# A change to a kernel

A Trainium2 kernel in raw Bass. Each change is traced through the code before it is run; then its result is given, and at the end why.

## The inputs

From the reference program:

~~~python
D_MODEL = 1024
BATCH = 1
SEQ = 512
DEPTH = 1
D_BRANCH = 512
N_BRANCHES = 3
EPS = 1e-6
GMLP_CHUNK = 128
GMLP_GROUPS = 4
GMLP_GDIM = D_BRANCH // GMLP_GROUPS
GLA_HEADS = 4
GLA_DK = D_BRANCH // 2 // GLA_HEADS
GLA_DV = D_BRANCH // GLA_HEADS
GLA_GATE_RANK = 16
GLA_GATE_TAU = 16.0
GLA_CHUNK = 64
DSA_HEADS = 4
DSA_HDIM = D_BRANCH // DSA_HEADS
DSA_IDX_HEADS = 4
DSA_IDX_DIM = 64
DSA_QBLOCK = 128
DSA_TOPK_MAX = 256
N_BUCKETS = 32
MAX_DISTANCE = 128
N_GROUPS = 4
EXPERTS_PER_GROUP = 4
N_EXPERTS = N_GROUPS * EXPERTS_PER_GROUP
D_EXPERT = 256
TOPK_IN_GROUP = 2
IN_SIZES = (
    D_BRANCH, D_BRANCH,
    GLA_HEADS * GLA_DK, GLA_HEADS * GLA_DK,
    GLA_HEADS * GLA_DV, GLA_HEADS * GLA_DV,
    GLA_GATE_RANK,
    DSA_HEADS * DSA_HDIM, DSA_HEADS * DSA_HDIM, DSA_HEADS * DSA_HDIM,
    DSA_IDX_HEADS * DSA_IDX_DIM, DSA_IDX_DIM, DSA_IDX_HEADS,
    N_BRANCHES * D_MODEL,
)
N_IN = sum(IN_SIZES)
MIX_WIDTH = D_MODEL
HEAD_DIM = 64
NSA_HEADS = 8
CONV_K = 3
def setup_inputs(seed=0):
    out = dict(first_inputs(seed))
    for name, value in second_inputs(seed + 1).items():
        if name != "x":
            out[name + "_2"] = value
    return out
def setup_inputs(seed=0):
    import zlib
    import numpy as np
    out = dict(_drawn_inputs(seed))
    spreads = {}
    factors = {'gmlp_ln_g': 5.03,
     'gmlp_ln_b': 32.152,
     'gmlp_b_s': 3.288,
     'gla_b_gate': 6.562,
     'gla_norm_g': 3.509,
     'dsa_qnorm_g': 8.0,
     'dsa_knorm_g': 8.0,
     'rel_bias': 2.714,
     'b_branch_gate': 4.902,
     'b_group': 49.258,
     'b_router': 55.357}
    for name, (base, spread) in spreads.items():
        noise = np.random.default_rng([zlib.crc32(name.encode()), seed]).standard_normal(out[name].shape)
        drawn = base * np.exp(spread * noise) if base else spread * noise
        out[name] = __import__('jax').numpy.asarray(drawn.astype(out[name].dtype))
    for name, factor in factors.items():
        out[name] = (out[name] * factor).astype(out[name].dtype)
    return out
~~~

## The kernel

This version passes the check below. Parts that the changes do not touch are left out, as marked.

~~~python
from contextlib import ExitStack
import numpy as np
import concourse.bass as bass
from concourse import mybir
from concourse.alu_op_type import AluOpType as ALU
ACT = mybir.ActivationFunctionType
F32 = mybir.dt.float32
F32R = mybir.dt.float32r
U32 = mybir.dt.uint32
I32 = mybir.dt.int32
AX = mybir.AxisListType
P = 128
S = 512
ST = S // P
D = 1024
KD = D // P
NEG = -1e30
NOT_ADMITTED = -3e38
PIECE = 16
RAW_SLOTS = 3
SPLIT_SLOTS = 2
PARTS = 4
PART = PIECE // PARTS
BANKS = 6
# ... lines 25 to 30 left out
EXPERTS, EPG = 16, 4
# ... lines 32 to 36 left out
def offsets(sizes):
    at, out = 0, {}
# ... lines 39 to 44 left out
CON, NCONST = offsets(CONST)
# ... lines 46 to 48 left out
STREAM = ([(f"mod{n}", 2) for n in range(4)]
# ... lines 50 to 56 left out
NPIECES = sum(n for _, n in STREAM)
KIND = []
for _name, _n in STREAM:
    for _ in range(_n):
        KIND.append("mod" if _name.startswith("mod") else "split")
MOE_AT = sum(n for name, n in STREAM[:[name for name, _ in STREAM].index("moe0")])
MOE_SPLIT = KIND[:MOE_AT].count("split")
MOE_PIECES = 12
TASK_BLOCKS = (2, 1, 1, 1, 2)
TASKS = len(TASK_BLOCKS)
LAST = TASKS - 1
TASK_SLOT = (0, 2, 3, 4, 5)
TASK_COL = (0, 2 * P, 3 * P, 2 * P, 0)
SLOT_BLOCKS = 7
SLOTS = SLOT_BLOCKS * P
KEPT = 5 * P
MOE_LOADS = TASKS * MOE_PIECES
KIND = KIND[:MOE_AT] + ["split"] * MOE_LOADS + KIND[MOE_AT + 4 * MOE_PIECES:]
# ... lines 75 to 87 stand in the diff
for _i, _kind in enumerate(KIND):
    if _kind == "split":
        _task = moe_task(_i)
        SPLIT_BY.append([])
# ... lines 92 to 98 left out
def build(nc, stream, xT, memT, cols_d, rows_d, const_d, wsT, gate2_d, relT, onehot, router_d,
          cw1_d, cw2_d, peT, out):
    ctx = ExitStack()
    with ctx:
        sems = {}
        def sem(name):
            if name not in sems:
                sems[name] = ctx.enter_context(nc.semaphore("s_" + name))
            return sems[name]
        def sb(name, shape, dt=F32):
            return ctx.enter_context(nc.sbuf_tensor("b_" + name, shape, dt))
        raw = sb("raw", [P, RAW_SLOTS, PIECE * P])
        whi = sb("whi", [P, SPLIT_SLOTS, PIECE * P], F32R)
        wlo = sb("wlo", [P, SPLIT_SLOTS, PIECE * P], F32R)
        hhi = sb("hhi", [P, KD, S], F32R)
        hlo = sb("hlo", [P, KD, S], F32R)
        ahi = sb("ahi", [P, KD, S], F32R)
        alo = sb("alo", [P, KD, S], F32R)
        X = sb("x", [P, KD, S])
        Y = sb("y", [P, KD, S])
# ... lines 119 to 126 left out
        slot_token = sb("slot_token", [P, SLOT_BLOCKS], U32)
        kept_at = sb("kept_at", [P, ST], U32)
        ARENA = 11264
        arena = sb("arena", [P, ARENA])
        ps = ctx.enter_context(nc.psum_tensor("ps", [P, BANKS + 2, 512], F32))
        h2_d = nc.dram_tensor("h2_tokens", (S, D), F32, kind="Internal").ap()
        w_d = nc.dram_tensor("expert_weights", (S, EPG), F32, kind="Internal").ap()
        y_d = nc.dram_tensor("slot_outputs", (KEPT + 1, D), F32, kind="Internal").ap()
# ... lines 135 to 137 left out
        def ar(off, n):
            assert off + n <= ARENA, (off, n)
            return arena[:, off:off + n]
        def tiles(ap, n):
            return ap.rearrange("p (a n) -> p a n", a=n)
        Xf = X[:, :, :].rearrange("p k s -> p (k s)")
        Yf = Y[:, :, :].rearrange("p k s -> p (k s)")
        ident = con[:, CON["ident"]:CON["ident"] + P]
# ... lines 146 to 209 left out
        gate2 = [ar(5760 + 512 * m, 512) for m in range(4)]
        gate3 = [ar(8192 + 512 * m, 512) for m in range(4)]
# ... lines 212 to 221 stand in the diff
        slot_w = small[:, 0:4 * SLOT_BLOCKS].rearrange("p (b n) -> p b n", b=SLOT_BLOCKS)
        last_id = small[:, 28:30]
# ... lines 224 to 232 left out
        ranked16 = scol[:, 100:116].rearrange("p (a n) -> p a n", a=ST)
        zeros = scol[:, 116:124]
# ... lines 235 to 244 stand in the diff
            return slice((2 + b) * P, (3 + b) * P)
        rstd_tok = small[:, 416:420]
# ... lines 247 to 253 left out
        cw1 = tiles(ar(3072, 4096), 2)
        chid = ar(8192, 128)
        cw2 = ar(8320, 128)
        pe_acc = ar(8448, 256)
        pe_s = small[:, 432:448]
# ... lines 259 to 286 left out
        marks = [0]
        bank_groups = {"main": list(range(BANKS)), "out": [BANKS, BANKS + 1], "side": [], "logits": [], "turned": []}
        turn = {group: 0 for group in bank_groups}
        released_by = {}
# ... lines 291 to 296 stand in the diff
        here = {"piece": -1, "tile": PIECE}
        def mark(ins, *keys):
            marks[0] += 1
            ins.then_inc(sem("matmuls_done"), 1)
            for k in keys:
                done[k] = marks[0]
        jobs1 = [("dsa", T, h, T + 1, (T + 1) * P) for T in range(ST) for h in range(4)]
        units2 = []
        for T in reversed(range(ST)):
# ... lines 306 to 322 left out
        last_job = {"dsa": {job[1]: i for i, job in enumerate(jobs1)}}
        TLAG = 3
# ... lines 325 to 349 stand in the diff
                b = bank_groups[group][turn[group] % len(bank_groups[group])]
                turn[group] += 1
                for one in (b, b + 1):
                    if one in released_by:
                        pe.wait_ge(sem(released_by[one][0]), released_by[one][1])
# ... lines 355 to 363 left out
            def split_part(part):
                name, n = SPLIT_BY[here["piece"]][part]
                pe.wait_ge(sem(name), n)
            def weight_tile():
# ... lines 368 to 372 left out
                n, slot = here["tile"], here["piece"] % SPLIT_SLOTS
                here["tile"] += 1
                return slot, n * P
            def piece_over(ins, *keys):
                mark(ins, *keys)
                piece_end.append(marks[0])
            def three(o, ahi_, alo_, bhi_, blo_, start, stop):
                pe.matmul(o, ahi_, bhi_, start=start, stop=False)
                pe.matmul(o, ahi_, blo_, start=False, stop=False)
                return pe.matmul(o, alo_, bhi_, start=False, stop=stop)
            def linear(key, outs, nk, hi, lo, k0, frees, split_key=None, n=S, ready=0):
                outs = list(outs)
                if split_key and 2 * nk == PIECE:
                    here["piece"] += 1
                    slot = here["piece"] % SPLIT_SLOTS
# ... lines 388 to 755 left out
            def slots_filled(key, blocks, times):
                pe.wait_ge(sem("in_slot"), times)
# ... lines 758 to 765 left out
            share_banks(main=[0, 1, 2, 3], turned=[4, 5], side=[6, 7])
            def next_piece():
                here["piece"] += 1
                return here["piece"] % SPLIT_SLOTS
            def slots_turned(t, qs=range(4)):
# ... lines 771 to 778 stand in the diff
                        for b in blocks:
                            c = (k % 2) * 2 * P + b * P
                            ins = pe.transpose(o[:, c:c + P], slot_rows[TASK_SLOT[t] + b][:, k * P:(k + 1) * P], ident)
                    mark(ins, ("slot_h", t, q))
            def act_turned(t, e):
                nb = TASK_BLOCKS[t]
                pe.wait_ge(sem("slot_act"), acts_by(t, e))
                o = open_bank(("act", t, e), "act_lo", "turned")
# ... lines 787 to 796 stand in the diff
                mark(ins, ("y", d))
            def spread_tile(d):
                blocks = range(TASK_BLOCKS[LAST])
                pe.wait_ge(sem("token_of"), TASK_BLOCKS[LAST])
                pe.wait_ge(sem("out_lo"), TASK_BLOCKS[LAST] * (d // 4 + 1))
                o = open_bank(("spread", d), "spread_added", "side")
                for b in blocks:
                    token_of = ahi[:, 0:4, token_cols(b)]
# ... lines 805 to 859 stand in the diff
                          spread_tile, added=True)
# ... lines 861 to 870 left out
            pe.wait_ge(sem("comp_in"), 16 * 3)
            pe.wait_ge(sem("pe_sum"), 2)
# ... lines 873 to 884 left out
            def conv_steps(upto):
                while conv_at[0] < upto:
# ... lines 887 to 890 left out
                    slot, c = weight_tile()
                    ins = three(conv_out[0], whi[:, slot, c:c + P], wlo[:, slot, c:c + P], hhi[:, k, :], hlo[:, k, :],
                                k == 0, k == KD - 1)
                    keys = [("conv", m)] if k == KD - 1 else []
# ... lines 895 to 1058 left out
        def bank(key, w=512):
            return ps[:, bank_of[key], 0:w]
        def finished(eng, key):
            eng.wait_ge(sem("matmuls_done"), done[key])
        PRODUCED = ("h1", "ya", "yb", "merged", "conv", "nsa", "mem")
        SIZE = {k: (list(SPLITS.values()) + [NSPLITS])[n + 1] - SPLITS[k] for n, k in enumerate(SPLITS)}
        UNSPLIT, at = {}, 0
# ... lines 1066 to 1070 left out
        def _(act):
# ... lines 1072 to 1074 left out
            def log_exp_table():
                if table[0] is None:
                    nc.scalar.preload_act_table_set("natural_log_exp_and_others")
                    table[0] = "log_exp"
            def run(ins, name, wait=False):
                count[name] = count.get(name, 0) + 1
                ins.then_inc(sem(name), 1)
                if wait:
                    act.wait_ge(sem(name), count[name])
# ... lines 1084 to 1127 left out
            def evacuate(key, dst, name, func=ACT.Copy, scale=1.0, bias=0.0, w=512, src=None):
                finished(act, key)
                src = bank(key, w) if src is None else src
                if func != ACT.Copy:
                    table[0] = None
                run(nc.scalar.activation(dst, src, func, scale=scale, bias=bias), name)
# ... lines 1134 to 1279 left out
            def pair_attention(units, name, out_of, after=None):
                log_exp_table()
                for i in range(len(units) + ULAG + 1):
# ... lines 1283 to 1292 left out
                    if i < len(units):
                        kind, T, _, nt, w = units[i]
# ... lines 1295 to 1336 left out
            for T in range(ST):
                for half in range(2):
                    if T == 0 and half == 0:
                        act.wait_ge(sem("h2_rstd_read"), 2)
                    evacuate(("h2_tok", T, half), h2_tok[:, T, half * 512:(half + 1) * 512], "h2_tok",
# ... lines 1342 to 1357 stand in the diff
                nb = TASK_BLOCKS[t]
                for k in (2 * q + i for q in qs for i in range(2)):
# ... lines 1360 to 1364 left out
            def act_hi(t, e):
                nb = TASK_BLOCKS[t]
                finished(act, ("act", t, e))
# ... lines 1368 to 1397 stand in the diff
            slot_hi(0)
            act.wait_ge(sem("combined"), 1)
            act.dma_start(w_d.rearrange("(a p) n -> p a n", p=P), small[:, 512:528].rearrange("p (a n) -> p a n", a=ST))\
# ... lines 1401 to 1436 stand in the diff
                square_for("sum_n0", k, X[:, k, :])
            rstd_of("sum_n0", D)
# ... lines 1439 to 1559 left out
        def _(dve):
            count = {}
            def run(ins, name="step", wait=True):
                count[name] = count.get(name, 0) + 1
                ins.then_inc(sem("dve_" + name if name == "step" else name), 1)
                if wait:
                    dve.wait_ge(sem("dve_" + name if name == "step" else name), count[name])
# ... lines 1567 to 1753 left out
            def index(T):
                w = (T + 1) * P
                sc = selmask[T]
                for h in range(4):
                    finished(dve, ("idx", T, h))
                    dst = sc if h == 0 else work[:, 0:w]
                    run(V.tensor_scalar(dst, bank(("idx", T, h), w), 0.0, iwt[:, T, h:h + 1], ALU.max, ALU.mult),
                        "index_read")
                    if h:
                        run(V.tensor_tensor(sc, sc, work[:, 0:w], ALU.add))
                run(V.tensor_tensor(sc[:, T * P:w], sc[:, T * P:w], noadm, ALU.add))
# ... lines 1765 to 1997 left out
            def slot_lo(t, qs=range(4)):
                nb = TASK_BLOCKS[t]
                cols_ = slice(TASK_COL[t], TASK_COL[t] + nb * P)
                for k in (2 * q + i for q in qs for i in range(2)):
                    c = (k % 2) * 2 * P
                    dve.wait_ge(sem("slot_hi"), KD * SLOT_ORDER.index(t) + (k | 1) + 1)
                    run(V.scalar_tensor_tensor(hlo[:, k, cols_], bank(("slot_h", t, k // 2))[:, c:c + nb * P],
                                               mod[:, 24 + k:25 + k], hhi[:, k, cols_].bitcast(F32),
                                               op0=ALU.add, op1=ALU.subtract), "slot_lo")
# ... lines 2007 to 2018 stand in the diff
                    else:
                        dve.wait_ge(sem("w_gathered"), 16 * (SLOT_BLOCKS - TASK_BLOCKS[0]))
# ... lines 2021 to 2028 stand in the diff
                    dve.wait_ge(sem("out_hi"), TASK_BLOCKS[LAST] * h + b + 1)
                    at_ = slot_cols(LAST, b)
                    run(V.tensor_tensor(hlo[:, 4 * h:4 * h + 4, at_], tiles(bank(("slot_out", LAST, h, b)), 4),
                                        hhi[:, 4 * h:4 * h + 4, at_].bitcast(F32), ALU.subtract), "out_lo")
            def tokens_of():
                for t in (2, 3):
                    finished(dve, ("slot_out", t, 1, 0))
                for b in range(TASK_BLOCKS[LAST]):
                    run(V.tensor_scalar(ahi[:, 0:4, token_cols(b)], tiles(count_up[:, 0:S], 4),
                                        last_id[:, b:b + 1], None, ALU.is_equal), "token_of")
            def added(key, d, name):
                finished(dve, key)
                run(V.scalar_tensor_tensor(X[:, d, :], bank(key), mod[:, 40 + d:41 + d], X[:, d, :],
                                           op0=ALU.mult, op1=ALU.add), name)
# ... lines 2043 to 2099 stand in the diff
                    n0_split(k - 1)
            n0_split(KD - 1)
# ... lines 2102 to 2138 left out
            def nsa_bias(unit, lg, pb):
# ... lines 2140 to 2151 left out
                dve.wait_ge(sem("dve_step"), count["step"])
# ... lines 2153 to 2158 left out
            def pair_attention(units, name, bias_of=None, gate_of=None, after=None):
# ... lines 2160 to 2165 left out
                for i in range(len(units) + 1):
# ... lines 2167 to 2200 left out
                    if i:
                        dve.wait_ge(sem("dve_step"), count["step"])
# ... lines 2203 to 2295 left out
        def _(pool):
            n, own = 0, 0
            def rows_gathered(t):
# ... lines 2299 to 2305 stand in the diff
                        slot_w[:, b, :], None, w_d,
                        bass.IndirectOffsetOnAxis(ap=slot_token[:, b:b + 1], axis=0)).then_inc(sem("w_gathered" if t else "first_w"), 16)
            def outputs_gathered():
                pool.wait_ge(sem("y_out"), 16 * 6)
                pool.wait_ge(sem("matmuls_done"), done["slot_h", LAST, 3])
# ... lines 2311 to 2317 stand in the diff
                r, s = i % RAW_SLOTS, n % SPLIT_SLOTS
                task = moe_task(i)
                if task == (0, 0):
                    pool.wait_ge(sem("slot_token"), 1)
                    pool.wait_ge(sem("h2_out"), 16 * ST)
                    rows_gathered(0)
                if not task:
                    pool.wait_ge(sem(f"raw_in{r}"), 16 * (i // RAW_SLOTS + 1))
                    if n >= SPLIT_SLOTS:
                        pool.wait_ge(sem("matmuls_done"), piece_end[n - SPLIT_SLOTS])
                for part in range(PARTS):
# ... lines 2329 to 2336 left out
                    else:
                        pool.wait_ge(sem("moe_hi"), PARTS * (n - MOE_SPLIT) + part + 1)
# ... lines 2339 to 2360 stand in the diff
            sp.dma_start(cols[:, :], cols_d).then_inc(sem("cols_in"), 16)
            used = {"mod": 0, "split": 0}
# ... lines 2363 to 2369 left out
            for i, kind in enumerate(KIND):
# ... lines 2371 to 2373 left out
                if i == 3 * RAW_SLOTS + 2:
                    sp.dma_start(Yf[0:33, 2048:2060], relT).then_inc(sem("tables_in"), 16)
                    sp.dma_start(Yf[0:33, 2060:2060 + VEC], onehot).then_inc(sem("tables_in"), 16)
# ... lines 2377 to 2386 left out
                if i == MOE_AT:
                    sp.wait_ge(sem("ranked"), 1)
                    at = []
                if MOE_AT <= i < MOE_AT + TASKS:
                    t = i - MOE_AT
# ... lines 2392 to 2398 stand in the diff
                    sp.wait_ge(sem("fg_read"), 1)
                    sp.dma_start(gain_row, rows_d[NROW:NROW + D].partition_broadcast(P)).then_inc(sem("gain_in"), 16)
                start = 0
                if i == MOE_AT:
                    start = PART * P
                    sp.dma_start(raw[:, i % RAW_SLOTS, 0:start], source[:, 0:start]).then_inc(sem("raw_first"), 16)
# ... lines 2405 to 2420 left out
def constants():
# ... lines 2422 to 2439 left out
    for name, a in row.items():
        at = CON["route"] + ROUTE[name]
        c[:, at:at + len(a)] = a
    at = CON["route"] + ROUTE["token"]
# ... lines 2444 to 2488 left out
    keys = moving_rows(np.concatenate([kc, vc, ks, kw], 1))
# ... lines 2490 to 2501 left out
    at = 0
# ... lines 2503 to 2513 left out
    stream = all_tiles.reshape(NPIECES, PIECE, P, P).transpose(0, 2, 1, 3).reshape(NPIECES, P, PIECE * P)
# ... lines 2515 to 2540 left out
def kernel(**inputs):
# ... lines 2542 to 2546 left out
    for name in _ORDER:
        a = np.ascontiguousarray(laid[name])
        arrays[f"in_{name}"] = a
        args.append(nc.dram_tensor(f"in_{name}", a.shape, mybir.dt.from_np(a.dtype), kind="ExternalInput").ap())
    args.append(nc.dram_tensor("out_0", (P, KD, S), F32, kind="ExternalOutput").ap())
# ... lines 2552 to 2555 left out
~~~

## The check

Each version is built for the chip and then run in the instruction-level simulator with its race detector on. The run must end, and the outputs must be finite and agree with the reference within bounds. A version can fail by a data race, a semaphore race, a deadlock, NaN or inf, wrong values, a read of memory that it has not written, or a refusal by the build. The simulator fills memory that was never written with NaN and refuses most reads of bytes that still belong to an earlier tile. The race detector takes semaphore waits and drains, with what follows from them, as order. Queue order serves between TensorE's matmuls and transposes, except in the row-tile case below; on another engine it does not order a compute instruction's write after an earlier compute instruction's read, whatever the distance. It also counts as data races, when nothing orders them, two engines on one PSUM bank and 32-partition quadrant, reads included; two matmuls from different row tiles of one tiling mode into one bank and quadrant; and two Pool instructions in which different Q7 cores both read or both write the same 16 partitions, the cores being counted from each operand's start partition. A wait on an engine's compute instruction covers its earlier compute instructions. Most reads of SBUF or PSUM bytes last written under another tensor's name are refused, padding included.

## Change 1, to the kernel above

~~~diff
--- before.py
+++ after.py
@@ -75,13 +75,26 @@
 NLOADS = len(KIND)
 ROUTE, NROUTE = offsets({"rank": 4, "tie": 4, "first": 4, "token": 4, "task": 5, "task3": 5, "task4": 5,
                          "base": 4, "base4": 4, "bounds": 2, "over": 4, "move": 4, "move3": 4, "move4": 4})
+PAIR_TASKS, SINGLE_TASKS = (0, LAST), (1, 2, 3)
+BEFORE = {1: None, 2: 1, 3: 2, 0: None, LAST: 0}
+GAPS = {n: 3 if n in (5, 9, 13, 17) else 2 for n in range(3, 19)}
+ORDER = []
+PAIR_AT = {}
+_singles = [(t, j) for t in SINGLE_TASKS for j in range(MOE_PIECES)]
+for _n, _piece in enumerate((t, j) for t in PAIR_TASKS for j in range(MOE_PIECES)):
+    PAIR_AT[_piece] = _n
+    ORDER.append(_piece)
+    for _ in range(GAPS.get(_n, 0)):
+        ORDER.append(_singles.pop(0))
+assert not _singles and len(ORDER) == MOE_LOADS
+ACTS = [(t, j // 2) for t, j in ORDER if j < 2 * EPG and j % 2]
+STAGES = [(t, (j - 2 * EPG) // 2) for t, j in ORDER if j >= 2 * EPG and j % 2 and t < LAST]
+ACT_BEHIND = {ORDER[p + 1]: (t, j // 2) for p, (t, j) in enumerate(ORDER) if j < 2 * EPG and j % 2}
 def moe_task(i):
-    return divmod(i - MOE_AT, MOE_PIECES) if MOE_AT <= i < MOE_AT + MOE_LOADS else None
-def moe_piece(j):
-    return {9: 10, 10: 9}.get(j, j)
+    return ORDER[i - MOE_AT] if MOE_AT <= i < MOE_AT + MOE_LOADS else None
 def lo_on_vector(t, j):
     if TASK_BLOCKS[t] == 1:
-        return () if j % 3 == 2 else tuple(range(PARTS))
+        return (0, 2, 3) if j % 2 else (0, 2)
     return () if (t, j) in ((0, 0), (0, 1)) else (PARTS - 1,)
 SPLIT_BY = []
 _own = {"weights_split": 0, "dve_split": 0}
@@ -212,10 +225,12 @@
         sil = [ar(512, 512), ar(1024, 512)]
         acts = [ar(1024, 512), ar(1536, 512)]
         slot_sil = [ar(2048, 512), ar(2560, 512)]
+        single_acts = [ar(10752, 256), ar(11008, 256)]
+        single_sil = [ar(10240, 256), ar(10496, 256)]
         h2f = tiles(ar(3072, 4096), KD)
         h2_tok = tiles(Yf[:, :], ST)
         y_tok = tiles(Yf[:, :], ST)
-        y_stage = tiles(Yf[:, 0:2 * D], 2)
+        y_stage = [Yf[:, 0:D], Yf[:, D:2 * D], ar(8704, D)]
         slot_rows = [ar(3072 + D * b, D) for b in range(5)] + [Yf[:, 2 * D:3 * D], Yf[:, 3 * D:4 * D]]
         in_slot = alo[:, 0:7, :].rearrange("p k s -> p (k s)").rearrange("p (a n) -> p a n", a=ST)
         count_up = ar(0, SLOTS)
@@ -235,10 +250,10 @@
         def route(name, n=4):
             at_ = CON["route"] + ROUTE[name]
             return con[:, at_:at_ + n]
-        def sil_of(e):
-            return tiles(slot_sil[e % 2], 2)
-        def act_of(e):
-            return tiles(acts[e % 2], 2)
+        def sil_of(t, e):
+            return tiles(slot_sil[e % 2], 2) if TASK_BLOCKS[t] == 2 else tiles(single_sil[e % 2], 1)
+        def act_of(t, e):
+            return tiles(acts[e % 2], 2) if TASK_BLOCKS[t] == 2 else tiles(single_acts[e % 2], 1)
         def slot_cols(t, b):
             return slice(TASK_COL[t] + b * P, TASK_COL[t] + (b + 1) * P)
         def token_cols(b):
@@ -291,6 +306,7 @@
         bank_of = {}
         handed = {}
         piece_end = []
+        part_end = []
         squares = []
         square_base = {}
         adds = [0]
@@ -325,25 +341,28 @@
         def heads(ap):
             return ap[:, :, 0:P].rearrange("p g (j n) -> p g j n", j=4)[:, :, :, 0:NCMP]
         def acts_by(t, e):
-            return EPG * sum(TASK_BLOCKS[:t]) + TASK_BLOCKS[t] * (e + 1)
+            return sum(TASK_BLOCKS[u] for u, _ in ACTS[:ACTS.index((t, e)) + 1])
         RSTDS_BY_H2 = 1 + 4 + 8 + 1
         def staged_by(t, h):
-            return 2 * sum(TASK_BLOCKS[:t]) + TASK_BLOCKS[t] * (h + 1)
+            return sum(TASK_BLOCKS[u] for u, _ in STAGES[:STAGES.index((t, h)) + 1])
         RSTDS_BY_N0 = 1 + 4 + 8 + 1 + 1
-        TURNED_BEHIND = {(0, 5): (1, (0, 1)), (0, 6): (1, (2, 3)), (0, 7): (2, (0, 1)), (0, 8): (2, (2, 3)),
-                         (0, 9): (4, (0, 1)), (0, 10): (4, (2, 3)), (1, 8): (3, (0, 1)), (1, 9): (3, (2, 3))}
-        Y_BEHIND = {5: (0, 1), 7: (2, 3), 8: (4, 5), 9: (6, 7)}
+        TURNED_BEHIND = {(0, 1): (1, (0, 1)), (0, 2): (1, (2,)), (0, 3): (1, (3,)),
+                         (1, 1): (2, (0,)), (1, 3): (2, (1,)), (1, 5): (2, (2,)), (1, 7): (2, (3,)),
+                         (1, 10): (4, (0,)), (1, 11): (4, (1,)), (2, 1): (4, (2,)), (2, 3): (4, (3,)),
+                         (2, 5): (3, (0,)), (2, 7): (3, (1,)), (2, 9): (3, (2,)), (2, 11): (3, (3,))}
+        Y_BEHIND = {9: (0, 1), 10: (2, 3, 4), 11: (5, 6, 7)}
         SLOT_ORDER = [0, 1, 2, 4, 3]
         block = ctx.enter_context(nc.Block())
         @block.tensor
         def _(pe):
-            def open_bank(key, frees, group="main", times=1):
+            def open_bank(key, frees, group="main", times=1, by=None):
                 b = bank_groups[group][turn[group] % len(bank_groups[group])]
                 turn[group] += 1
                 if b in released_by:
                     pe.wait_ge(sem(released_by[b][0]), released_by[b][1])
-                handed[frees] = handed.get(frees, 0) + times
-                released_by[b] = frees, handed[frees]
+                if by is None:
+                    by = handed[frees] = handed.get(frees, 0) + times
+                released_by[b] = frees, by
                 bank_of[key] = b
                 return ps[:, b, :]
             def open_pair(key, frees, group, times=1):
@@ -771,8 +790,10 @@
                 blocks = range(TASK_BLOCKS[t])
                 if t == 0:
                     pe.wait_ge(sem("first_gathered"), 16 * TASK_BLOCKS[0])
+                elif t == 1:
+                    pe.wait_ge(sem("single_gathered"), 16)
                 else:
-                    pe.wait_ge(sem("rows_gathered"), 16 * (SLOT_BLOCKS - TASK_BLOCKS[0]))
+                    pe.wait_ge(sem("rows_gathered"), 16 * (SLOT_BLOCKS - TASK_SLOT[2]))
                 for q in qs:
                     o = open_bank(("slot_h", t, q), "slot_lo", "turned", 2)
                     for k in (2 * q, 2 * q + 1):
@@ -787,10 +808,10 @@
                 for i in range(2):
                     for b in range(nb):
                         ins = pe.transpose(o[:, (i * nb + b) * P:(i * nb + b + 1) * P],
-                                           act_of(e)[:, b, i * P:(i + 1) * P], ident)
+                                           act_of(t, e)[:, b, i * P:(i + 1) * P], ident)
                 mark(ins, ("act", t, e))
             def y_turned(d):
-                pe.wait_ge(sem("y_gathered"), 16 * ST)
+                pe.wait_ge(sem("single_gathered"), 16 * (1 + ST))
                 o = open_bank(("y", d), "spread_added", "side")
                 for T in range(ST):
                     ins = pe.transpose(o[:, T * P:(T + 1) * P], y_tok[:, T, d * P:(d + 1) * P], ident)
@@ -805,55 +826,64 @@
                     pe.matmul(o, hhi[:, d, slot_cols(LAST, b)], token_of, start=b == 0, stop=False)
                     ins = pe.matmul(o, hlo[:, d, slot_cols(LAST, b)], token_of, start=False, stop=b == blocks[-1])
                 mark(ins, ("spread", d))
-            def beside(t, j):
+            def gate_up(t, j):
+                blocks = range(TASK_BLOCKS[t])
+                e, half = divmod(j, 2)
+                slot = next_piece()
+                if half == 0:
+                    for b in blocks:
+                        open_bank(("slot_gu", t, e, b), "slot_act", by=acts_by(t, e) - blocks[-1] + b)
+                for n in range(PARTS):
+                    k = 4 * half + n
+                    split_part(n)
+                    if e == 0:
+                        pe.wait_ge(sem("slot_lo"), KD * SLOT_ORDER.index(t) + k + 1)
+                    for b in blocks:
+                        ins = three(ps[:, bank_of["slot_gu", t, e, b], :], hhi[:, k, slot_cols(t, b)], hlo[:, k, slot_cols(t, b)],
+                                    whi[:, slot, n * 512:(n + 1) * 512], wlo[:, slot, n * 512:(n + 1) * 512],
+                                    k == 0, k == KD - 1)
+                        if k == KD - 1 and b < blocks[-1]:
+                            mark(ins, ("slot_gu", t, e, b))
+                    part_over(ins, n, *([("slot_gu", t, e, blocks[-1])] if k == KD - 1 else []))
+            def down_rows(t, j):
+                blocks = range(TASK_BLOCKS[t])
+                h, third = divmod(j - 2 * EPG, 2)
+                slot = next_piece()
+                if third == 0:
+                    for b in blocks:
+                        if t == LAST:
+                            open_bank(("slot_out", t, h, b), "out_lo")
+                        else:
+                            open_bank(("slot_out", t, h, b), "y_staged", by=staged_by(t, h) - blocks[-1] + b)
+                for m in range(PARTS):
+                    f = 4 * third + m
+                    split_part(m)
+                    pe.wait_ge(sem("act_lo"), ACTS.index((t, f // 2)) + 1)
+                    for b in blocks:
+                        ins = three(ps[:, bank_of["slot_out", t, h, b], :], ahi[:, f, slot_cols(t, b)], alo[:, f, slot_cols(t, b)],
+                                    whi[:, slot, m * 512:(m + 1) * 512], wlo[:, slot, m * 512:(m + 1) * 512],
+                                    f == 0, f == KD - 1)
+                        if f == KD - 1 and b < blocks[-1]:
+                            mark(ins, ("slot_out", t, h, b))
+                    part_over(ins, m, *([("slot_out", t, h, blocks[-1])] if f == KD - 1 else []))
+            def part_over(ins, n, *keys):
+                mark(ins, *keys)
+                part_end.append(marks[0])
+                if n == PARTS - 1:
+                    piece_end.append(marks[0])
+            slots_turned(0)
+            for t, j in ORDER:
+                if j < 2 * EPG:
+                    gate_up(t, j)
+                else:
+                    down_rows(t, j)
+                if (t, j) in ACT_BEHIND:
+                    act_turned(*ACT_BEHIND[t, j])
                 if (t, j) in TURNED_BEHIND:
                     slots_turned(*TURNED_BEHIND[t, j])
-                if t == LAST and j in Y_BEHIND:
-                    for d in Y_BEHIND[j]:
+                if t == LAST:
+                    for d in Y_BEHIND.get(j, ()):
                         y_turned(d)
-            slots_turned(0)
-            for t in range(TASKS):
-                blocks = range(TASK_BLOCKS[t])
-                for e in range(EPG):
-                    for half in range(2):
-                        slot = next_piece()
-                        if half == 0:
-                            o = [open_bank(("slot_gu", t, e, b), "slot_act") for b in blocks]
-                        for n in range(4):
-                            k = 4 * half + n
-                            split_part(n)
-                            if e == 0:
-                                pe.wait_ge(sem("slot_lo"), KD * SLOT_ORDER.index(t) + k + 1)
-                            for b in blocks:
-                                ins = three(o[b], hhi[:, k, slot_cols(t, b)], hlo[:, k, slot_cols(t, b)],
-                                            whi[:, slot, n * 512:(n + 1) * 512], wlo[:, slot, n * 512:(n + 1) * 512],
-                                            k == 0, k == KD - 1)
-                                if k == KD - 1 and b < blocks[-1]:
-                                    mark(ins, ("slot_gu", t, e, b))
-                        piece_over(ins, *([("slot_gu", t, e, blocks[-1])] if half else []))
-                        if half == 0 and e:
-                            act_turned(t, e - 1)
-                        beside(t, 2 * e + half)
-                o = {}
-                for n, (third, h) in enumerate(((0, 0), (0, 1), (1, 0), (1, 1))):
-                    slot = next_piece()
-                    if third == 0:
-                        for b in blocks:
-                            o[h, b] = open_bank(("slot_out", t, h, b), "out_lo" if t == LAST else "y_staged")
-                    for m in range(4):
-                        f = 4 * third + m
-                        split_part(m)
-                        pe.wait_ge(sem("act_lo"), EPG * t + f // 2 + 1)
-                        for b in blocks:
-                            ins = three(o[h, b], ahi[:, f, slot_cols(t, b)], alo[:, f, slot_cols(t, b)],
-                                        whi[:, slot, m * 512:(m + 1) * 512], wlo[:, slot, m * 512:(m + 1) * 512],
-                                        f == 0, f == KD - 1)
-                            if f == KD - 1 and b < blocks[-1]:
-                                mark(ins, ("slot_out", t, h, b))
-                    piece_over(ins, *([("slot_out", t, h, blocks[-1])] if third else []))
-                    if n == 0:
-                        act_turned(t, EPG - 1)
-                    beside(t, 2 * EPG + n)
             share_banks(main=[0, 1, 2, 3, 4], side=[5, 6, 7])
             linear_summed([(("kcvc", 0), "kcvc_read"), (("kcvc", 1), "kcvc_read"),
                            (("kskw", 0), "kskw_read"), (("kskw", 1), "kskw_read")], by_rows, hhi, hlo, "n0", "sum_n0",
@@ -1342,16 +1372,19 @@
                              scale=tok_rstd[:, T:T + 1])
                 act.wait_ge(sem("h2_tok"), 2 * T + 2)
                 act.dma_start(h2_d[T * P:(T + 1) * P, :], h2_tok[:, T, :]).then_inc(sem("h2_out"), 16)
-            def weight_hi(t, j):
-                i, n = MOE_AT + MOE_PIECES * t + j, MOE_SPLIT + MOE_PIECES * t + j
+            def weight_hi(p):
+                i, n = MOE_AT + p, MOE_SPLIT + p
                 if i == MOE_AT:
                     act.wait_ge(sem("raw_first"), 16)
                 else:
                     act.wait_ge(sem(f"raw_in{i % RAW_SLOTS}"), 16 * (i // RAW_SLOTS + 1))
-                act.wait_ge(sem("matmuls_done"), piece_end[n - SPLIT_SLOTS])
+                if p < SPLIT_SLOTS:
+                    act.wait_ge(sem("matmuls_done"), piece_end[n - SPLIT_SLOTS])
                 for part in range(PARTS):
                     if i == MOE_AT and part == 1:
                         act.wait_ge(sem(f"raw_in{i % RAW_SLOTS}"), 16 * (i // RAW_SLOTS + 1))
+                    if p >= SPLIT_SLOTS:
+                        act.wait_ge(sem("matmuls_done"), part_end[PARTS * (p - SPLIT_SLOTS) + part])
                     c = slice(part * PART * P, (part + 1) * PART * P)
                     run(nc.scalar.activation(whi[:, n % SPLIT_SLOTS, c], raw[:, i % RAW_SLOTS, c], ACT.Copy), "moe_hi")
             def slot_hi(t, qs=range(4)):
@@ -1368,30 +1401,30 @@
                 src = tiles(bank(("act", t, e), 2 * nb * P), 2)
                 run(nc.scalar.activation(ahi[:, 2 * e:2 * e + 2, TASK_COL[t]:TASK_COL[t] + nb * P], src, ACT.Copy), "act_hi")
             def slot_silu(t, e):
-                if t or e >= 2:
-                    act.wait_ge(sem("slot_act"), acts_by(t, e - 2) if e >= 2 else acts_by(t - 1, e + 2))
+                if e >= 2 or BEFORE[t] is not None:
+                    act.wait_ge(sem("slot_act"), acts_by(t, e - 2) if e >= 2 else acts_by(BEFORE[t], e + 2))
                 for b in range(TASK_BLOCKS[t]):
                     finished(act, ("slot_gu", t, e, b))
-                    run(nc.scalar.activation(sil_of(e)[:, b, :], bank(("slot_gu", t, e, b), 256), ACT.Silu), "slot_silu")
+                    run(nc.scalar.activation(sil_of(t, e)[:, b, :], bank(("slot_gu", t, e, b), 256), ACT.Silu), "slot_silu")
             def out_hi(h):
                 for b in range(TASK_BLOCKS[LAST]):
                     finished(act, ("slot_out", LAST, h, b))
                     run(nc.scalar.activation(hhi[:, 4 * h:4 * h + 4, slot_cols(LAST, b)],
                                              tiles(bank(("slot_out", LAST, h, b)), 4), ACT.Copy), "out_hi")
             def stage_of(t, b):
-                return b if TASK_BLOCKS[t] == 2 else (t + 1) % 2
+                return y_stage[{0: b, 1: 2, 2: 2, 3: 0}[t]]
             def staged(t, h):
-                if t and h == 0:
+                if t > 1 and h == 0:
                     act.wait_ge(sem("y_out"), 16 * (1 + TASK_SLOT[t]))
                 for b in range(TASK_BLOCKS[t]):
-                    evacuate(("slot_out", t, h, b), y_stage[:, stage_of(t, b), h * 512:(h + 1) * 512], "y_staged")
+                    evacuate(("slot_out", t, h, b), stage_of(t, b)[:, h * 512:(h + 1) * 512], "y_staged")
                 if h:
                     act.wait_ge(sem("y_staged"), staged_by(t, 1))
                     for b in range(TASK_BLOCKS[t]):
                         at_ = (TASK_SLOT[t] + b) * P
-                        act.dma_start(y_d[at_:at_ + P, :], y_stage[:, stage_of(t, b), :]).then_inc(sem("y_out"), 16)
-            weight_hi(0, 0)
-            weight_hi(0, 1)
+                        act.dma_start(y_d[at_:at_ + P, :], stage_of(t, b)).then_inc(sem("y_out"), 16)
+            weight_hi(0)
+            weight_hi(1)
             act.wait_ge(sem("route_diff"), 1)
             log_exp_table()
             run(nc.scalar.activation(stat[:, 8:12], stat[:, 8:12], ACT.Exp), "route_exp")
@@ -1401,36 +1434,26 @@
                 .then_inc(sem("w_out"), 16)
             act.dma_start(y_d[KEPT:KEPT + 1, :].rearrange("o (p a) -> (o p) a", p=P), zeros).then_inc(sem("y_out"), 16)
             table[0] = None
-            def turned_hi(t, j):
+            for p, (t, j) in enumerate(ORDER):
+                if p + SPLIT_SLOTS < MOE_LOADS:
+                    weight_hi(p + SPLIT_SLOTS)
+                if j < 2 * EPG and j % 2:
+                    slot_silu(t, j // 2)
+                    if (t, j) == (LAST, 2 * EPG - 1):
+                        log_exp_table()
+                if (t, j) in ACT_BEHIND:
+                    act_hi(*ACT_BEHIND[t, j])
                 if (t, j) in TURNED_BEHIND:
                     slot_hi(*TURNED_BEHIND[t, j])
-            for t in range(TASKS):
-                for e in range(EPG):
-                    weight_hi(t, 2 * e + 2)
-                    if e:
-                        act_hi(t, e - 1)
-                    turned_hi(t, 2 * e)
-                    slot_silu(t, e)
-                    if t == LAST and e == EPG - 1:
-                        log_exp_table()
-                    weight_hi(t, 2 * e + 3)
-                    turned_hi(t, 2 * e + 1)
-                weight_hi(t, 10)
-                act_hi(t, EPG - 1)
-                turned_hi(t, 8)
-                if t == 0:
-                    act.dma_start(cw1[:, :, :], cw1_d).then_inc(sem("comp_in"), 16)
-                    act.dma_start(cw2, cw2_d).then_inc(sem("comp_in"), 16)
-                    act.dma_start(pe_s, peT).then_inc(sem("comp_in"), 16)
-                weight_hi(t, 11)
-                turned_hi(t, 9)
-                for h in range(2):
+                    if TURNED_BEHIND[t, j] == (2, (3,)):
+                        act.dma_start(cw1[:, :, :], cw1_d).then_inc(sem("comp_in"), 16)
+                        act.dma_start(cw2, cw2_d).then_inc(sem("comp_in"), 16)
+                        act.dma_start(pe_s, peT).then_inc(sem("comp_in"), 16)
+                if j >= 2 * EPG and j % 2:
                     if t < LAST:
-                        staged(t, h)
-                        weight_hi(t + 1, h)
+                        staged(t, (j - 2 * EPG) // 2)
                     else:
-                        out_hi(h)
-                    turned_hi(t, 10 + h)
+                        out_hi((j - 2 * EPG) // 2)
             for k in range(KD):
                 hi_of("n0", k, hhi[:, k, :], src=X[:, k, :], ready=("spread_added", KD + k + 1),
                       gain=col("norms", k))
@@ -2007,12 +2030,12 @@
             def act_lo(t, e):
                 nb = TASK_BLOCKS[t]
                 cols_ = slice(TASK_COL[t], TASK_COL[t] + nb * P)
-                dve.wait_ge(sem("act_hi"), EPG * t + e + 1)
+                dve.wait_ge(sem("act_hi"), ACTS.index((t, e)) + 1)
                 run(V.tensor_tensor(alo[:, 2 * e:2 * e + 2, cols_], tiles(bank(("act", t, e), 2 * nb * P), 2),
                                     ahi[:, 2 * e:2 * e + 2, cols_].bitcast(F32), ALU.subtract), "act_lo")
             def slot_act(t, e):
-                if t or e >= 2:
-                    finished(dve, ("act", t, e - 2) if e >= 2 else ("act", t - 1, e + 2))
+                if e >= 2 or BEFORE[t] is not None:
+                    finished(dve, ("act", t, e - 2) if e >= 2 else ("act", BEFORE[t], e + 2))
                 if e == 0:
                     if t == 0:
                         dve.wait_ge(sem("first_w"), 16 * TASK_BLOCKS[0])
@@ -2021,8 +2044,8 @@
                 for b in range(TASK_BLOCKS[t]):
                     n = acts_by(t, e) - TASK_BLOCKS[t] + b + 1
                     dve.wait_ge(sem("slot_silu"), n)
-                    run(V.scalar_tensor_tensor(act_of(e)[:, b, :], bank(("slot_gu", t, e, b))[:, 256:512],
-                                               slot_w[:, TASK_SLOT[t] + b, e:e + 1], sil_of(e)[:, b, :],
+                    run(V.scalar_tensor_tensor(act_of(t, e)[:, b, :], bank(("slot_gu", t, e, b))[:, 256:512],
+                                               slot_w[:, TASK_SLOT[t] + b, e:e + 1], sil_of(t, e)[:, b, :],
                                                op0=ALU.mult, op1=ALU.mult), "slot_act")
             def out_lo(h):
                 for b in range(TASK_BLOCKS[LAST]):
@@ -2043,57 +2066,44 @@
             def n0_split(k):
                 lo_of("n0", k, hlo[:, k, :], hhi[:, k, :], X[:, k, :], gain=col("norms", k))
                 add_squares_behind("sum_n0", k)
-            def weight_lo(t, j):
-                n = MOE_SPLIT + MOE_PIECES * t + j
-                i = MOE_AT + MOE_PIECES * t + j
-                for part in lo_on_vector(t, j):
+            def weight_lo(p):
+                i, n = MOE_AT + p, MOE_SPLIT + p
+                for part in lo_on_vector(*ORDER[p]):
                     c = slice(part * PART * P, (part + 1) * PART * P)
-                    dve.wait_ge(sem("moe_hi"), PARTS * (MOE_PIECES * t + j) + part + 1)
+                    dve.wait_ge(sem("moe_hi"), PARTS * p + part + 1)
                     run(V.tensor_tensor(wlo[:, n % SPLIT_SLOTS, c], raw[:, i % RAW_SLOTS, c],
                                         whi[:, n % SPLIT_SLOTS, c].bitcast(F32), ALU.subtract), "dve_split", False)
-            def position_steps(m0):
-                dve.wait_ge(sem("comp_in"), 16 * 3)
-                for m in range(m0, m0 + 4):
-                    for i in range(2):
-                        a_, w_ = pe_acc[:, i * P:(i + 1) * P], cw1[:, i, m * P:(m + 1) * P]
-                        if m == 0:
-                            run(V.tensor_scalar(a_, w_, pe_s[:, 0:1], None, ALU.mult))
-                        else:
-                            run(V.scalar_tensor_tensor(a_, w_, pe_s[:, m:m + 1], a_, op0=ALU.mult, op1=ALU.add),
-                                "pe_sum" if m == PIECE - 1 else "step")
-            def turned_lo(t, j):
-                if (t, j) in TURNED_BEHIND:
-                    slot_lo(*TURNED_BEHIND[t, j])
-                if t == LAST and j in Y_BEHIND:
-                    for d in Y_BEHIND[j]:
-                        added(("y", d), d, "spread_added")
+            def position_step(m):
+                if m == 0:
+                    dve.wait_ge(sem("comp_in"), 16 * 3)
+                for i in range(2):
+                    a_, w_ = pe_acc[:, i * P:(i + 1) * P], cw1[:, i, m * P:(m + 1) * P]
+                    if m == 0:
+                        run(V.tensor_scalar(a_, w_, pe_s[:, 0:1], None, ALU.mult))
+                    else:
+                        run(V.scalar_tensor_tensor(a_, w_, pe_s[:, m:m + 1], a_, op0=ALU.mult, op1=ALU.add),
+                            "pe_sum" if m == PIECE - 1 else "step")
             best_two()
             slot_lo(0)
             weighed()
-            for t in range(TASKS):
-                weight_lo(t, 0)
-                weight_lo(t, 1)
-                for e in range(EPG):
-                    weight_lo(t, 2 * e + 2)
-                    if e:
-                        act_lo(t, e - 1)
-                    turned_lo(t, 2 * e)
-                    slot_act(t, e)
-                    weight_lo(t, 2 * e + 3)
-                    turned_lo(t, 2 * e + 1)
-                    if t == LAST:
-                        position_steps(4 * e)
-                        if e == 0:
-                            tokens_of()
-                weight_lo(t, 10)
-                act_lo(t, EPG - 1)
-                turned_lo(t, 8)
-                weight_lo(t, 11)
-                for j in (9, 10, 11):
-                    turned_lo(t, j)
-                if t == LAST:
-                    for h in range(2):
-                        out_lo(h)
+            for p, (t, j) in enumerate(ORDER):
+                if p + SPLIT_SLOTS < MOE_LOADS:
+                    weight_lo(p + SPLIT_SLOTS)
+                if j < 2 * EPG and j % 2:
+                    slot_act(t, j // 2)
+                if (t, j) in ACT_BEHIND:
+                    act_lo(*ACT_BEHIND[t, j])
+                if (t, j) in TURNED_BEHIND:
+                    slot_lo(*TURNED_BEHIND[t, j])
+                if PAIR_AT.get((t, j), 0) >= 8:
+                    position_step(PAIR_AT[t, j] - 8)
+                if (t, j) == (LAST, 2 * EPG):
+                    tokens_of()
+                if t == LAST and j >= 2 * EPG:
+                    if j % 2:
+                        out_lo((j - 2 * EPG) // 2)
+                    for d in Y_BEHIND.get(j, ()):
+                        added(("y", d), d, "spread_added")
             for k in range(KD):
                 added(("spread", k), k, "spread_added")
                 if k:
@@ -2299,7 +2309,7 @@
                 for b in range(TASK_SLOT[t], TASK_SLOT[t] + TASK_BLOCKS[t]):
                     nc.gpsimd.indirect_dma_start(
                         slot_rows[b], None, h2_d,
-                        bass.IndirectOffsetOnAxis(ap=slot_token[:, b:b + 1], axis=0)).then_inc(sem("rows_gathered" if t else "first_gathered"), 16)
+                        bass.IndirectOffsetOnAxis(ap=slot_token[:, b:b + 1], axis=0)).then_inc(sem(("first_gathered", "single_gathered", "rows_gathered")[min(t, 2)]), 16)
             def weights_gathered(t):
                 for b in range(TASK_SLOT[t], TASK_SLOT[t] + TASK_BLOCKS[t]):
                     nc.gpsimd.indirect_dma_start(
@@ -2311,7 +2321,7 @@
                 for T in range(ST):
                     nc.gpsimd.indirect_dma_start(
                         y_tok[:, T, :], None, y_d,
-                        bass.IndirectOffsetOnAxis(ap=kept_at[:, T:T + 1], axis=0)).then_inc(sem("y_gathered"), 16)
+                        bass.IndirectOffsetOnAxis(ap=kept_at[:, T:T + 1], axis=0)).then_inc(sem("single_gathered"), 16)
             for i, kind in enumerate(KIND):
                 if kind == "mod":
                     continue
@@ -2339,22 +2349,22 @@
                     nc.gpsimd.tensor_tensor(wlo[:, s, c], raw[:, r, c], whi[:, s, c].bitcast(F32), ALU.subtract)\
                         .then_inc(sem("weights_split"), 1)
                 n += 1
+                if task == (0, 1):
+                    pool.wait_ge(sem("slot_token"), 2)
+                    rows_gathered(1)
                 if task == (0, 2):
                     pool.wait_ge(sem("w_out"), 16)
                     weights_gathered(0)
-                    pool.wait_ge(sem("slot_token"), 2)
-                    rows_gathered(1)
+                    rows_gathered(2)
                 if task == (0, 3):
-                    rows_gathered(2)
+                    rows_gathered(LAST)
                     weights_gathered(1)
-                if task == (0, 4):
-                    rows_gathered(LAST)
                     weights_gathered(2)
-                if task == (0, 5):
+                if task == (1, 0):
                     rows_gathered(3)
                     weights_gathered(3)
                     weights_gathered(LAST)
-                if task == (LAST, 2):
+                if task == (LAST, 9):
                     outputs_gathered()
         @block.sync
         def _(sp):
@@ -2392,7 +2402,7 @@
                     at.append(sp.value_load(group_at[0:1, t:t + 1], min_val=0, max_val=3 * MOE_PIECES))
                 if moe_task(i):
                     t, j = moe_task(i)
-                    source = stream[at[t] + (MOE_AT + moe_piece(j))]
+                    source = stream[at[t] + (MOE_AT + j)]
                 else:
                     source = stream[i if i < MOE_AT else i - MOE_PIECES]
                 if i == first_of_group1:
~~~

### Trace

1. Hunks in order.
 - The module level builds `ORDER` (60 pieces, singles between pairs), `ACTS`, `STAGES`, `ACT_BEHIND`, `PAIR_AT`. It drops `moe_piece` and makes `lo_on_vector` mix parts.
 - The arena gains `single_sil` (10240..10752), `single_acts` (10752..11264) and a third `y_stage` at 8704..9728.
 - `sil_of`/`act_of` take `t`. `part_end` is added.
 - `acts_by`, `staged_by`, `TURNED_BEHIND`, `Y_BEHIND` and `open_bank(by=)` change.
 - PE waits on `single_gathered` or on `rows_gathered` counts. Its loop becomes `gate_up`/`down_rows` over `ORDER`.
 - ACT, DVE and Pool loops follow `ORDER`. `cw1`, `cw2` and `pe_s` load earlier. SP drops the piece remap.

2. `ORDER` by hand. `GAPS` has 16 entries of 2 plus four extras, so 36 singles, and `not _singles` holds. Positions: p0-3 = (0,0)..(0,3); p4,5 = (1,0),(1,1); p6 = (0,4); p7,8 = (1,2),(1,3); p9 = (0,5); p10-12 = (1,4)..(1,6); p13 = (0,6); p14,15 = (1,7),(1,8); p16 = (0,7); p17,18 = (1,9),(1,10); p19 = (0,8); p20,21 = (1,11),(2,0); p22 = (0,9); p26 = (0,10); p29 = (0,11); p32 = (4,0); p35 = (4,1); p38 = (3,0); p54 = (3,11); p55..59 = (4,7)..(4,11).

3. Does dropping `moe_piece` load the wrong tiles? The old use order (third, h) = (0,0),(0,1),(1,0),(1,1) with 9 and 10 exchanged means the stream holds h-major rows. The new `h, third = divmod(j - 2 * EPG, 2)` uses j = 8, 9, 10, 11 as (h0,0),(h0,1),(h1,0),(h1,1). The source matches. `at[t]` is loaded at i = MOE_AT + t, and task 1 first appears at p4, after `at[1]`.

4. Can a round-robin bank in main [0..3] be reopened before its group ends, which would deadlock PE on itself?
 - p0 takes 0,1 (ends p1); p2 takes 2,3 (p3); p4 takes 0 (p5); p6 takes 1,2 (p9); p7 takes 3 (p8); p10 takes 0 (p11); p12 takes 1 (p14); p13 takes 2,3 (p16).
 - p15 takes 0 (p17); p18 takes 1 (p20); p19 takes 2,3 (p22); p21 takes 0 (p23); p24 takes 1 (p25); p26 takes 2,3 (p29).
 - p27 takes 0, p30 takes 1, p32 takes 2,3 (p35), p33 takes 0 (p34), p36 takes 1 (p37).
 - p38 takes 2 (p40), after p35. p39 takes 3,0 (p42); p41 takes 1 (p43); p44 takes 2 (p46); p45 takes 3,0 (p48); p47 takes 1 (p49); p50 takes 2 (p51); p52 takes 3,0 (p55); p53 takes 1 (p54).
 - p56 takes 2,3 after p51 and p55. p58 takes 0,1 after p55 and p54.

 Every owner ends before its reopening. The `by` values number `slot_act` in `ACTS` order and `y_staged` in `STAGES` order, the orders in which DVE and ACT walk `ORDER`.

5. Weight slots. ACT's `weight_hi(p+2)` waits `part_end[PARTS * p + part]`, appended by `part_over` once per part in PE order. Matmuls complete in program order by the Trainium skill's TensorE page, so the mark covers all blocks. DVE and Pool wait `moe_hi` for that part before writing `wlo`, so they inherit that order. Is a split missing for p0 and p1, now that DVE starts at `weight_lo(2)`? `lo_on_vector` returns `()` for (0,0) and (0,1), so Pool does them. The code that fills `SPLIT_BY` and the SP wait that frees `raw` are left out, and so are not judged with the new (0, 2, 3) parts.

6. Cycle among engines. In iteration p ACT waits PE piece p, then silu(p), then `act_hi` of the act from p-1. PE turns that act after piece p, waiting `slot_act` from DVE iteration p-1. DVE's iteration p-1 waits on `moe_hi` of p+1 and, for that act, on `slot_silu` of p-1, which ACT gives after PE piece p-1. Turned banks 4,5 see at most two opens per piece after the first four, each freed in the iteration before or during the same one. No engine waits on its own future.

7. Hidden states across tasks: columns. Task 4 shares columns 0..255 with task 0. It is first turned behind p18, after task 0's last gate-up, p16. Its first act lands behind p36, after task 0's last down, p29. Task 3 shares 256..383 with task 1: turned behind p28 against p14, acts behind p41 against p20. `tokens_of` at p56 waits the `slot_out` marks of tasks 2 and 3, p37 and p54. All are behind PE marks.

8. Readiness of turned slots. `SLOT_ORDER` 0,1,2,4,3 agrees with positions: task 1 at p1-3, task 2 at p5,8,11,14, task 4 at p18,20,23,25, task 3 at p28,31,34,37. First uses are p4, p21, p32, p38. `rows_gathered` is 16*(7-3) = 64, from tasks 2 (1), 4 (2), 3 (1): four blocks. Pool issues the last after p4, and PE needs them after p5.

9. `single_gathered` is used twice. Can the output gathers satisfy the wait of 16? They issue after `done["slot_h", LAST, 3]`, a PE mark later than PE's waits for task 1 at p1..p3. The wait of 80 = 16*(1+4) is the full sum. No foreign increment can meet either wait.

10. `y_stage`. Task 0 uses Y0 and Y1, tasks 1 and 2 use 8704..9728, task 3 uses Y0. Task 2 waits `y_out` 64: zeros, two of task 0 (p29), one of task 1 (p20), exactly what is issued before p34. Task 3 waits 80, adding task 2. The outputs' gather waits 96 and PE's last read of Y's upper half, so `y_tok` overwrites nothing live. Pool reaches it after p57's split, with ACT's p54 staging already possible, so no circle.

11. `cw1` (3072..7168) overwrites `slot_rows` 0..3. It is issued at p14 after `slot_hi(2, (3,))`, which needs PE's q=3 transpose of task 2, the last reader of those rows. Task 3's row starts at 7168, clear of it. `pe_acc` 8448..8704 ends where the third stage starts. `position_step` runs at n = 8..23, m = 0..15, with `pe_sum` twice at m = 15 and `comp_in` waited at m = 0.

12. Pair and single buffers. `BEFORE` gives 2 after 1, 3 after 2, LAST after 0. `slot_silu` waits the DVE read two experts back, and `slot_act` waits the matching `("act", ...)` mark. `single_acts` ends at 11264 = `ARENA`. Earlier users of 10240..11264 stand in omitted lines, and `gate3` ends at 10240.

13. The tail. y0,1 come behind p57, y2-4 behind p58, y5-7 behind p59, on banks 6,7. DVE's `added` follows `out_lo(h)` in the same iteration, and ACT's `out_hi` waits a PE mark placed before those transposes. Y additions number 8, so `KD + k + 1` still fits. Silu ends at (LAST,7), before the log-exp preload. The remaining ACT work there is Copy, which the Trainium skill's ScalarE page lists in every set.

14. Weighing. No fault appears in the printed lines. The riskiest new access is the early `cw1` load over gathered rows, closed by `slot_hi(*TURNED_BEHIND[t, j])` before it. What remains open is the omitted `raw` release with the mixed splits and the omitted earlier uses of the arena's end. A pass is expected, and a data race is the likeliest way to miss it.

Verdict before the run: it passes the check (chance of passing: 77 in 100).

### Result

The version passed the check. It also gave the right result on a Trainium2 chip.

## Why change 1 passed

A near version failed with a semaphore race:

~~~text
SemaphoreRace: PE (I-2962) waits for semaphore $150 s_first_gathered >= 32, which can be met by Pool (I-14756) (incremented it to 16), Pool (I-14759) (incremented it to 32) and also by Pool (I-14759) (incremented it to 32), Pool (I-14779) (incremented it to 48): on hardware the wait may pass after either.
~~~

From that version to this one (the hunks that bear on the fault; 4 others are left out):

~~~diff
--- before.py
+++ after.py
@@ -789,6 +789,8 @@
             def slots_turned(t, qs=range(4)):
                 blocks = range(TASK_BLOCKS[t])
-                if t < 2:
-                    pe.wait_ge(sem("first_gathered"), 16 * (TASK_SLOT[t] + TASK_BLOCKS[t]))
+                if t == 0:
+                    pe.wait_ge(sem("first_gathered"), 16 * TASK_BLOCKS[0])
+                elif t == 1:
+                    pe.wait_ge(sem("single_gathered"), 16)
                 else:
                     pe.wait_ge(sem("rows_gathered"), 16 * (SLOT_BLOCKS - TASK_SLOT[2]))
@@ -2308,5 +2310,5 @@
                     nc.gpsimd.indirect_dma_start(
                         slot_rows[b], None, h2_d,
-                        bass.IndirectOffsetOnAxis(ap=slot_token[:, b:b + 1], axis=0)).then_inc(sem("rows_gathered" if t > 1 else "first_gathered"), 16)
+                        bass.IndirectOffsetOnAxis(ap=slot_token[:, b:b + 1], axis=0)).then_inc(sem(("first_gathered", "single_gathered", "rows_gathered")[min(t, 2)]), 16)
             def weights_gathered(t):
                 for b in range(TASK_SLOT[t], TASK_SLOT[t] + TASK_BLOCKS[t]):
~~~

The risky place is the split of the row gathers over semaphores. In `slots_turned(0)`, PE waits `first_gathered` for `16 * TASK_BLOCKS[0]` = 32. Pool now issues `rows_gathered(1)` right after the split of (0, 1) and a wait of 2 on `slot_token`. The split needs only ACT's `weight_hi(0)` and `weight_hi(1)`, not PE's passage of that wait, and the message shows that `slot_token` does not hold Pool back until then either. Three gathers can therefore be in flight together.

In the near version tasks 0 and 1 shared the semaphore (`"rows_gathered" if t > 1 else "first_gathered"`). The message shows the result: a third increment, I-14779, takes it to 48, so 32 can be met by different pairs, and task 0's rows may not have landed. The Trainium skill's page "DMA: Bandwidth & Descriptors" states the rule: where DMAs in flight share a semaphore, a later one's increments can fill the count that was meant for an earlier one, and the writes of different DMAs are not ordered with each other.

Here the tuple `("first_gathered", "single_gathered", "rows_gathered")[min(t, 2)]` leaves 32 as `first_gathered`'s full total and 64 as `rows_gathered`'s. `single_gathered` is reused for the outputs, but `outputs_gathered` first waits `done["slot_h", LAST, 3]`. PE makes that mark after its waits for 16, so only 16 is in play earlier, and the later wait for 80 is the full total. In the kernel before the change only task 0 incremented `first_gathered`.

The trace in hindsight. The forecast was right. Step 9 decided it for `single_gathered`; step 8 counted `rows_gathered` to its total of 64. The 32 of `first_gathered`, where the near version broke, was never examined.

Step 13 is false in "`added` follows `out_lo(h)` in the same iteration": that holds for j = 9 and 11. At j = 10 (p58, y2 to y4) the guard `if j % 2:` skips `out_lo`; no fault follows.

Step 1 is false in "`cw1`, `cw2` and `pe_s` load earlier", and step 14 repeats it in "the riskiest new access is the early `cw1` load". The old loop issued these loads behind (0, 8), the ninth piece, straight after `slot_hi` of task 2 for (2, 3). The new loop issues them behind p14, the fifteenth piece, straight after `slot_hi` of task 2 for (3,). The load is later in the stream, and its order behind task 2's last transposes is not new.

The recounted order, banks, `y_out` waits (64, 80, 96) and columns agree. Step 5 left `SPLIT_BY` and the `raw` release unseen, step 12 the earlier arena users, and step 11 leans on `slot_hi`'s left-out body. The pass settles these doubts for the simulator; the chip run gave the right result.

To carry over. When a reordered kernel issues gathers earlier, check for each wait that its count is the full total of the increments on that semaphore, save those ordered after the wait, as behind a mark the waiter makes after it, or after the increments that the wait counts.
